# A change to a kernel

A Trainium2 kernel in raw Bass. Each change is traced through the code before it is run; then its result is given, and at the end why.

## The inputs

From the reference program:

~~~python
D_MODEL = 1024
BATCH = 1
SEQ = 2048
DEPTH = 1
CHUNK = 64
RMS_EPS = 1e-6
GDN_HEADS = 8
GDN_DK = 128
GDN_DV = 128
GDN_CONV = 4
SWA_HEADS = 16
SWA_KV_HEADS = 2
SWA_HEAD_DIM = 64
SWA_WINDOW = 128
SWA_BAND_CHUNKS = SWA_WINDOW // CHUNK
REL_BUCKETS = 32
REL_MAX_DIST = 128
GDN_QK_W = GDN_HEADS * GDN_DK
GDN_V_W = GDN_HEADS * GDN_DV
GDN_CONV_CH = 2 * GDN_QK_W + GDN_V_W
SWA_Q_W = SWA_HEADS * SWA_HEAD_DIM
SWA_KV_W = SWA_KV_HEADS * SWA_HEAD_DIM
IN_SPLITS = (GDN_QK_W, GDN_QK_W, GDN_V_W, GDN_HEADS, GDN_HEADS, GDN_V_W,
             SWA_Q_W, SWA_KV_W, SWA_KV_W, SWA_Q_W, D_MODEL, D_MODEL)
D_IN = sum(IN_SPLITS)
SPLIT_POINTS = tuple(int(v) for v in np.cumsum(IN_SPLITS)[:-1])
kernel_name = "hybrid_gdn_swa_sink_gated_merge"
_drawn_inputs = setup_inputs
def setup_inputs(seed: int = 0) -> dict:
    key = jax.random.key(seed)
    ks = jax.random.split(key, 14)
    f32 = jnp.float32
    nrm = jax.random.normal
    x = nrm(ks[0], (BATCH, SEQ, D_MODEL), f32)
    norm_w = 1.0 + 0.02 * nrm(ks[1], (DEPTH, D_MODEL), f32)
    w_in = nrm(ks[2], (DEPTH, D_MODEL, D_IN), f32) * D_MODEL ** -0.5
    conv_w = nrm(ks[3], (DEPTH, GDN_CONV, GDN_CONV_CH), f32) * GDN_CONV ** -0.5
    a_log = jnp.log(jax.random.uniform(ks[4], (DEPTH, GDN_HEADS), f32, minval=1.0, maxval=16.0))
    dt = jnp.exp(jax.random.uniform(ks[5], (DEPTH, GDN_HEADS), f32,
                                    minval=math.log(1e-3), maxval=math.log(1e-1)))
    dt_bias = dt + jnp.log(-jnp.expm1(-dt))
    gdn_norm_w = 1.0 + 0.02 * nrm(ks[6], (DEPTH, GDN_DV), f32)
    attn_sinks = nrm(ks[7], (DEPTH, SWA_HEADS), f32)
    w_o_a = nrm(ks[8], (DEPTH, GDN_V_W, D_MODEL), f32) * GDN_V_W ** -0.5
    w_o_b = nrm(ks[9], (DEPTH, SWA_Q_W, D_MODEL), f32) * SWA_Q_W ** -0.5
    w_out = nrm(ks[10], (DEPTH, D_MODEL, D_MODEL), f32) * D_MODEL ** -0.5
    rel_bias = 0.5 * nrm(ks[11], (REL_BUCKETS, SWA_HEADS), f32)
    final_norm_w = 1.0 + 0.02 * nrm(ks[12], (D_MODEL,), f32)
    return {"x": x, "norm_w": norm_w, "w_in": w_in, "conv_w": conv_w, "a_log": a_log,
            "dt_bias": dt_bias, "gdn_norm_w": gdn_norm_w, "attn_sinks": attn_sinks,
            "w_o_a": w_o_a, "w_o_b": w_o_b, "w_out": w_out, "rel_bias": rel_bias,
            "final_norm_w": final_norm_w}
def setup_inputs(seed=0):
    import zlib
    import numpy as np
    out = dict(_drawn_inputs(seed))
    spreads = {}
    factors = {'norm_w': 4.999, 'gdn_norm_w': 8.0, 'attn_sinks': 8.0, 'final_norm_w': 2.887}
    for name, (base, spread) in spreads.items():
        noise = np.random.default_rng([zlib.crc32(name.encode()), seed]).standard_normal(out[name].shape)
        drawn = base * np.exp(spread * noise) if base else spread * noise
        out[name] = __import__('jax').numpy.asarray(drawn.astype(out[name].dtype))
    for name, factor in factors.items():
        out[name] = (out[name] * factor).astype(out[name].dtype)
    return out
~~~

## The kernel

This version passes the check below. Parts that the changes do not touch are left out, as marked.

~~~python
from contextlib import ExitStack
import numpy as np
import concourse.bass as bass
from concourse import mybir
P = 128
D = 1024
KT = D // P
SEQ = 2048
TB = 512
NB = SEQ // TB
NT = TB // P
H = 8
CH = 64
NC = TB // CH
DH = 64
CONV = 4
TILE = KT * P
EPS = 1e-6
# ... lines 19 to 25 left out
SLOTS = 3
# ... lines 27 to 31 left out
IDENT, UPTO, AFTER, NEGSTRICT, ONES = range(5)
# ... lines 33 to 44 left out
USES = tile_uses()
USE = {use: n for n, use in enumerate(USES)}
WEIGHTS = list(dict.fromkeys((kind, i) for kind, _, i in USES))
WEIGHT = [WEIGHTS.index((kind, i)) for kind, _, i in USES]
# ... lines 49 to 61 left out
        self.eng, self.sem, self.base, self.k = eng, sem, base, 0
# ... lines 63 to 70 left out
def build_program(nc, x, w_tiles, norm_w, gdn_norm_w, decay_bias, step_const, bias, final_w, masks, saved, out):
    with ExitStack() as ctx:
        def sb(name, shape, dt=F32):
            return ctx.enter_context(nc.sbuf_tensor(name, shape, dt))
        def sem(name, n=None):
            if n is None:
                return ctx.enter_context(nc.semaphore(name))
            return [ctx.enter_context(nc.semaphore(f"{name}{i}")) for i in range(n)]
        hT_hi = sb("hT_hi", [P, KT, TB], F32R)
        hT_lo = sb("hT_lo", [P, KT, TB], F32R)
        oa_hi = sb("oa_hi", [P, H, TB], F32R)
        oa_lo = sb("oa_lo", [P, H, TB], F32R)
        ob_hi = sb("ob_hi", [P, H, TB], F32R)
        ob_lo = sb("ob_lo", [P, H, TB], F32R)
        w_raw = sb("w_raw", [P, 2, TILE])
        w_sl = sb("w_sl", [P, SLOTS, 2, TILE], F32R)
        area1 = sb("area1", [P, 7 * TB])
        area2 = sb("area2", [P, 15 * TB])
        kb = sb("kb", [P, CH + TB])
        vb = sb("vb", [P, CH + TB])
        vwin = sb("vwin", [P, NC, P])
        zraw = sb("zraw", [P, 3, CONV - 1 + TB])
        hist = sb("hist", [P, H, 3, CONV - 1])
        za = sb("za", [P, 2, TB])
        zb = sb("zb", [P, 2, TB])
# ... lines 96 to 101 left out
        mk = sb("mk", [P, 5, P])
        after_r = sb("after_r", [P, P], F32R)
# ... lines 104 to 106 left out
        fw = sb("fw", [P, D])
        bias_sb = sb("bias_sb", [P, 2, 2, P])
        stc = sb("stc", [P, 2, 3 * CONV + 1])
        nw = sb("nw", [P, KT])
        gnw = sb("gnw", [P, 1])
        db = sb("db", [P, 2, H])
        nea = sb("nea", [P, H])
        ba = sb("ba", [P, NT, 2 * H])
        pa = sb("pa", [P, 6, NT, H])
        sc_all = sb("sc_all", [P, 5, NT, H])
# ... lines 117 to 123 stand in the diff
        qo = sb("qo", [P, 2, NT])
        rqo = sb("rqo", [P, 2, NT])
        kn = sb("kn", [P, NT])
        rk2 = sb("rk2", [P, NT])
# ... lines 128 to 139 left out
        qkv = area1[:, 0:6 * TB].rearrange("p (r i t) -> p r i t", r=2, i=3)
        def scratch(i, n=1):
            return area2[:, i * TB:(i + n) * TB]
        def chunks(ap):
            return ap.rearrange("p (t c) -> p t c", t=NT)
        g_up = [gu[:, 0, :, :], gu[:, 1, :, :]]
        dec = chunks(scratch(1))
        dec_u = chunks(scratch(2))
        dec_n = chunks(scratch(3))
# ... lines 149 to 151 left out
        p_sb = [blocks(area2[:, 4 * TB:4 * TB + NT * CH]), blocks(area2[:, 4 * TB + NT * CH:5 * TB])]
        z_sb = p_sb[0]
        ptt = chunks(scratch(5))
        od = blocks(area2[:, 6 * TB:6 * TB + NT * CH])
        t11 = blocks(area2[:, 6 * TB + NT * CH:7 * TB])
        tt = chunks(scratch(8))
        junk_q, junk_k = chunks(scratch(4)), chunks(scratch(9))
        attn = dec
        kd = chunks(scratch(11))
        vr = chunks(scratch(12))
        o_sb = chunks(scratch(13))
        ez = [scratch(10), scratch(14)]
        lg = dec_n
        pts = dec_u
# ... lines 166 to 172 stand in the diff
        gate += [area1[:, i * TB:(i + 1) * TB] for i in (3, 4, 5)] + [scratch(i) for i in range(8, 15)]
        bank = [ctx.enter_context(nc.psum_tensor(f"bank{i}", [P, TB], F32)) for i in range(8)]
        def bch(i):
            return bank[i][:, :].rearrange("p (t c) -> p t c", t=NT)
        def pv(b):
            return b[:, 0:NT * CH].rearrange("p (t c) -> p t c", t=NT)
        const_in = sem("const_in")
        zeroed = sem("zeroed")
        const_ready = sem("const_ready")
        raw_in = sem("raw_in", 2)
        hi_ready = sem("hi_ready")
        lo_ready = sem("lo_ready")
        w_saved = sem("w_saved", SLOTS)
# ... lines 186 to 196 stand in the diff
        h_lo = sem("h_lo")
        ba_done = sem("ba_done")
        ba_read = sem("ba_read")
        vwin_t = sem("vwin_t")
# ... lines 201 to 215 left out
        ot_read = sem("ot_read")
# ... lines 217 to 272 left out
        x2_landed = sem("x2_landed")
        res_half = sem("res_half")
        res_ready = sem("res_ready")
        y_ssq = sem("y_ssq")
# ... lines 277 to 282 stand in the diff
        act_pro = sem("act_pro")
        DVE_PRO, DVE_HEAD, DVE_PROJ, ACT_PRO = 12, 20, 10, 3
        def after(eng, s, n):
            if n > 0:
                eng.wait_ge(s, n)
        block = ctx.enter_context(nc.Block())
        @block.sync
        def _(sp):
# ... lines 291 to 296 stand in the diff
                s, f = n % SLOTS, WEIGHT[n]
                if FRESH[n]:
                    sp.wait_ge(lo_ready, f + 1)
                    sp.dma_start(saved[f], w_sl[:, s, :, :].rearrange("p a n -> p (a n)").bitcast(F32)).then_inc(w_saved[s], 16)
                    if f + 2 < TILES:
                        load_raw(f + 2)
                else:
                    if FRESH[n - SLOTS]:
                        sp.wait_ge(w_saved[s], 16 * saves(n - SLOTS))
                    first = WEIGHT.index(f)
                    sp.wait_ge(w_saved[first % SLOTS], 16 * saves(first))
                    sp.wait_ge(tile_done, n - SLOTS + 1)
                    sp.dma_start(w_sl[:, s, :, :].rearrange("p a n -> p (a n)").bitcast(F32), saved[f]).then_inc(w_in[s], 16)
        @block.gpsimd
        def _(pool):
# ... lines 312 to 318 left out
            def low_part(n):
                f, s = WEIGHT[n], n % SLOTS
# ... lines 321 to 323 left out
            fresh = iter([n for n in range(len(USES)) if FRESH[n]])
            def low(count):
                for _ in range(count):
                    for n in [next(fresh, None)]:
                        if n is not None:
                            low_part(n)
            def power(dst, src, n, src_ready, value, ready):
                pool.wait_ge(src_ready, value)
                pool.tensor_tensor(dst, src, half[:, 0:n], ALU.pow).then_inc(ready, 1)
            def decays(h, n1):
                pool.wait_ge(sc_ready, n1)
                pool.wait_ge(g_split, (n1 - 1) // H + 1)
                for up, g in zip(g_up, (g_hi[:, :, :].bitcast(F32), g_lo[:, :, :])):
                    ins = pool.tensor_tensor(up, mk[:, UPTO:UPTO + 1, :].to_broadcast([P, NT, P]),
                                             g[:, :, h, None].to_broadcast([P, NT, P]), ALU.mult)
                ins.then_inc(gup_ready, 1)
            def head(h, n1, last):
                power(rk[:, :], ssk[:, :], NT, ssk_ready, n1, rk_ready)
                pool.wait_ge(dec_ready, n1)
                pool.tensor_tensor(dec_n, dec, mk[:, NEGSTRICT:NEGSTRICT + 1, :].to_broadcast([P, NT, P]),
# ... lines 344 to 346 left out
                    pool.wait_ge(dec_done, n1)
                    decays(h + 1, n1 + 1)
                low(2)
# ... lines 350 to 358 stand in the diff
                decays(0, b * H + 1)
                if b == 0:
                    low(SLOTS)
                for h in range(H):
                    head(h, b * H + h + 1, h == H - 1)
                low(GATE_TILES - FILL_GATES - SLOTS - 1)
                if b + 1 < NB:
# ... lines 366 to 383 stand in the diff
                if n >= SLOTS and FRESH[n - SLOTS]:
                    act.wait_ge(w_saved[s], 16 * saves(n - SLOTS))
                act.activation(w_sl[:, s, 0, :], w_raw[:, f % 2, :], ACT.Copy).then_inc(hi_ready, 1)
            def product(n):
                act.wait_ge(tile_done, n + 1)
            def rounds(n):
                return n + SLOTS < len(USES) and FRESH[n + SLOTS]
# ... lines 391 to 415 stand in the diff
                ch = Chain(act, act_pro, b * ACT_PRO)
                product(n)
                act.activation(ba_t, bank[bank_of(n)][:, :], ACT.Copy).then_inc(z_read[bank_of(n)], 1)
# ... lines 419 to 421 left out
                ch.inc(act.activation(kb[:, 0:CH], kb[:, TB:TB + CH], ACT.Copy))
                ch.link(act.activation(vb[:, 0:CH], vb[:, TB:TB + CH], ACT.Copy))
                product(n + 1)
                act.activation(kb[:, CH:CH + TB], bank[bank_of(n + 1)][:, :], ACT.Copy).then_inc(z_read[bank_of(n + 1)], 1)
                refill(n + 1)
                yield
                act.wait_ge(pre_exp, b1)
# ... lines 429 to 431 left out
                act.activation(vb[:, CH:CH + TB], bank[bank_of(n + 2)][:, :], ACT.Copy).then_inc(z_read[bank_of(n + 2)], 1)
                act.wait_ge(sp_in, b1)
# ... lines 434 to 436 left out
                for v, bk in enumerate((7, 6)):
                    act.wait_ge(vwin_t, b * 2 + v + 1)
                    act.activation(vwin[:, v * NT:(v + 1) * NT, :], bch(bk), ACT.Copy).then_inc(vwin_ready, 1)
                yield
                act.wait_ge(cums, b1)
                act.activation(sc_all[:, EGC:ETAIL + 1, :, :].rearrange("p q t h -> p (q t h)"),
                               bank[7][:, 0:3 * NT * H], ACT.Exp).then_inc(ecums, 1)
                assert ch.k == ACT_PRO
                yield
            def project(b, h):
                par, n1, n = h % 2, b * H + h + 1, USE["head", b, h * HEAD_TILES]
# ... lines 448 to 450 left out
                act.dma_start(bias_sb[:, par, :, :], bias[n1 - 1]).then_inc(step_in, 16)
# ... lines 452 to 454 left out
                def conv_in(i):
                    bk = bank_of(n + i)
                    product(n + i)
                    act.activation(zraw[:, i, CONV - 1:], bank[bk][:, :], ACT.Copy).then_inc(z_read[bk], 1)
# ... lines 459 to 477 left out
                bk = bank_of(n + 3)
# ... lines 479 to 481 left out
                act.activation(qbd[DH:P, :, CH:P], zq[DH:P], ACT.Copy, scale=DH ** -0.5).then_inc(z_read[bk], 1)
# ... lines 483 to 487 left out
                for i in (3, 4):
                    product(n + i + 1)
                    act.wait_ge(silu_ready[i - 2], n1)
                    act.activation(ez[i % 2], bank[bank_of(n + i + 1)][:, :], ACT.Tanh, scale=0.5).then_inc(tanh_z[i], 1)
                    refill(n + i + 1)
                    yield
            def gates(b, js):
                for j in js:
                    n = USE["gate", b, j]
                    product(n)
                    act.activation(gate[j], bank[bank_of(n)][:, :], ACT.Tanh, scale=0.5).then_inc(z_read[bank_of(n)], 1)
# ... lines 499 to 506 left out
            def head(par, n1, fill):
                n4, n6 = ((n1 - 1) * i for i in (NT, LEVELS + 1))
                sc = scs[:, par, :, :]
                def squares(dst, src, ready, i, junk):
                    act.wait_ge(tr_done[i], n1)
                    for t in range(NT):
                        ins = act.activation(junk[:, t, :], src[:, t, :], ACT.Square,
                                             accum_out=dst[:, t:t + 1])
# ... lines 515 to 519 left out
                def p_copy(l):
                    act.wait_ge(p_done, n6 + (l + 1))
                    if l:
                        act.activation(p_sb[l % 2], pv(bank[5]), ACT.Copy).then_inc(p_ready, 1)
                    else:
                        for lo, hi in HALVES:
                            act.activation(p_sb[0][lo:hi], bch(5)[lo:hi, :, lo:hi], ACT.Copy)
                        act.activation(od[CH:P], bch(5)[CH:P, :, 0:CH], ACT.Copy).then_inc(p_ready, 1)
# ... lines 528 to 546 left out
                def softmax_exp(g):
                    act.wait_ge(nmx_ready[g], n1)
                    for t in range(NT):
                        act.activation(lg[:, t, :], lg[:, t, :], ACT.Exp, bias=nmx[:, t:t + 1],
                                       accum_out=psum_row[:, t:t + 1])
                    act.activation(esink[:, :], nmx[:, :], ACT.Exp, bias=sink).then_inc(exp_ready[g], 1)
                def probs_copy(g):
                    act.wait_ge(prt_done[g], n1)
                    act.activation(pts, bch(4), ACT.Copy).then_inc(pts_ready[g], 1)
# ... lines 556 to 562 left out
                act.activation(t11[0:CH], bch(7)[0:CH, :, 0:CH], ACT.Copy).then_inc(t11_ready, 1)
                def state(t):
# ... lines 565 to 568 left out
                    act.activation(y_sb[:, t % 2, :], bank[5][:, 0:P], ACT.Copy).then_inc(y_ready, 1)
# ... lines 570 to 588 left out
            pro = prologue(0)
            next(pro)
            next(pro)
            next(pro)
            first = project(0, 0)
            next(first)
            next(pro)
            next(first)
            next(first)
            next(pro)
            for _ in first:
                pass
            for b in range(NB):
                b1 = b + 1
                for h in range(H):
                    gen = project(b, h + 1) if h + 1 < H else last_fill(b)
                    def fill(n):
                        for _ in range(n):
                            next(gen, None)
                    head(h % 2, b * H + h + 1, fill)
                more = b + 1 < NB
                if more:
                    act.wait_ge(ot_done, b1 * H)
                    load_x(b1)
                for j in range(FILL_GATES, GATE_TILES):
                    for _ in gates(b, (j,)):
# ... lines 615 to 620 stand in the diff
                        h_high(b1, 2 * c + 1)
                    n = USE["ya", b, c]
                    if rounds(n):
                        product(n)
                        refill(n)
                if more:
                    act.wait_ge(xt_done, (b + 2) * KT)
                act.dma_start(y_out, x[b]).then_inc(x2_landed, 16)
                for c in range(KT):
                    n = USE["yb", b, c]
# ... lines 631 to 634 left out
                    act.activation(oa_hi[:, c, :], gate[2 * c], ACT.Copy, scale=0.5).then_inc(m_hi, 1)
                pro = prologue(b1) if more else iter(())
                next(pro, None)
                next(pro, None)
                next(pro, None)
                for i in range(OUT_TILES):
                    n = USE["out", b, i]
                    if rounds(n):
                        product(n)
# ... lines 644 to 661 stand in the diff
            def copy(dst, src):
                return dve.tensor_scalar(dst, src, 1.0, None, ALU.mult)
            def norm_x(j):
# ... lines 665 to 696 stand in the diff
                dve.wait_ge(ba_done, b1)
                dve.tensor_copy(ba[:, :, :], bch(6)[:, :, 0:2 * H]).then_inc(ba_read, 1)
                dve.wait_ge(ba_read, b1)
                y = pa[:, 0, :, :]
                ch.inc(dve.tensor_tensor(y, ba[:, :, H:2 * H], db[:, 1:2, :].to_broadcast([P, NT, H]), ALU.add))
# ... lines 702 to 704 left out
                dve.wait_ge(exps, b1)
                e, w = pa[:, 3, :, :], pa[:, 4, :, :]
                dve.tensor_scalar(w, e, 1.0, None, ALU.add).then_inc(sp_in, 1)
                dve.wait_ge(sp_in, b1)
                ch.link(dve.tensor_scalar(pa[:, 5, :, :], w, -1.0, None, ALU.add))
# ... lines 710 to 713 left out
                ch.link(dve.tensor_tensor(y, y, e, ALU.add))
                ch.link(dve.tensor_scalar(pa[:, 2, :, :], pa[:, 2, :, :], 1.0, None, ALU.add))
                ch.link(dve.reciprocal(sc_all[:, BETA, :, :], pa[:, 2, :, :]))
                dve.wait_ge(lns, b1)
                ch.link(dve.tensor_tensor(y, y, pa[:, 1, :, :], ALU.add))
                dve.tensor_tensor(sc_all[:, G, :, :], y, nea[:, None, :].to_broadcast([P, NT, H]), ALU.mult).then_inc(g_ready, 1)
                dve.wait_ge(g_ready, b1)
# ... lines 721 to 727 left out
            def project(b, h):
                par, n1, hh, n = h % 2, b * H + h + 1, h, USE["head", b, h * HEAD_TILES]
                ch = Chain(dve, dve_proj, (n1 - 1) * DVE_PROJ)
                def silu(i, z, dst, ready):
                    dve.wait_ge(tanh_z[i], n1)
                    dve.scalar_tensor_tensor(dst, ez[i % 2], 1.0, z, ALU.add, ALU.mult).then_inc(ready, 1)
                    yield
                after(dve, head_dve_done, n1 - 2)
                after(dve, ot_done, n1 - 2)
                if h:
                    scalars(b, h)
                ch.inc(copy(zraw[:, :, 0:CONV - 1], hist[:, hh, :, :]))
                dve.wait_ge(step_in, n1 * 32)
                for i in range(3):
                    dve.wait_ge(z_read[bank_of(n + i)], reads_before(n + i) + 1)
                    ch.sync()
                    acc = qkv[:, par, i, :]
                    ch.inc(dve.tensor_scalar(acc, zraw[:, i, 0:TB], stc[:, par, CONV * i:CONV * i + 1], None, ALU.mult))
                    yield
                    for k in range(1, CONV):
                        ch.sync()
                        ins = dve.scalar_tensor_tensor(acc, zraw[:, i, k:k + TB], stc[:, par, CONV * i + k:CONV * i + k + 1],
                                                       acc, ALU.mult, ALU.add)
                        if k < CONV - 1:
                            ch.inc(ins)
                            yield
                        else:
                            ins.then_inc(conv_ready[i], 1)
                    if i == 2:
                        copy(hist[:, hh, :, :], zraw[:, :, TB:TB + CONV - 1]
                             ).then_inc(zraw_free, 1)
                        dve.wait_ge(zraw_free, n1)
                    yield
                    yield from silu(i, acc, acc, silu_ready[i])
                for i, dst in ((3, za), (4, zb)):
                    slot = bank_of(n + i + 1)
                    yield from silu(i, bank[slot][:, :], dst[:, par, :], z_read[slot])
                assert ch.k == DVE_PROJ, ch.k
            def head(b, hh, fill):
# ... lines 767 to 775 left out
                dve.tensor_scalar(ssk[:, :], ssq[:, 1, :], 4 * EPS, None, ALU.add).then_inc(ssk_ready, 1)
# ... lines 777 to 804 left out
                def level(l):
# ... lines 806 to 808 left out
                    if l > 1:
                        dve.wait_ge(tt_ready, n5 + l - 1)
                        dve.tensor_tensor(ptt[:, :, CH:P], bch(6)[:, :, CH:P], ptt[:, :, CH:P], ALU.add).then_inc(tt_ready, 1)
# ... lines 812 to 834 left out
                def quotient(g):
# ... lines 836 to 838 left out
                    dve.tensor_tensor(lg, lg, rden[:, :, None].to_broadcast([P, NT, P]), ALU.mult).then_inc(prob_ready[g], 1)
                def gated(g):
# ... lines 841 to 843 left out
                    dve.tensor_tensor(zb[:, par, part], bank[3][:, 0:NT * CH], zb[:, par, part], ALU.mult).then_inc(pv_read[g], 1)
# ... lines 845 to 863 left out
                for t in range(NT):
# ... lines 865 to 871 left out
                    dve.scalar_tensor_tensor(s_cur[:, (t + 1) % 2, :], s_cur[:, t % 2, :], sc[:, EGL, t:t + 1], bank[6][:, 0:P],
                                             ALU.mult, ALU.add).then_inc(s_ready, 1)
                    dve.wait_ge(ay_done, n4 + (t + 1))
                    dve.wait_ge(o1_ready, n4 + (t + 1))
                    dve.tensor_tensor(o_sb[:, t, :], bank[7][:, 0:P], o1_sb[:, t % 2, :], ALU.add).then_inc(o_ready, 1)
# ... lines 877 to 887 left out
                dve.tensor_scalar(qo[:, 1, :], qo[:, 1, :], 1.0 / (P * P), EPS, ALU.mult, ALU.add).then_inc(qo_ready, 1)
# ... lines 889 to 896 left out
                dve.tensor_tensor(o_sb, o_sb, fo[:, :, None].to_broadcast([P, NT, P]), ALU.mult).then_inc(on_ready, 1)
# ... lines 898 to 901 left out
                dve.scalar_tensor_tensor(zat, bank[4][:, :], gnw[:, 0:1], zat, ALU.mult, ALU.mult).then_inc(ot_read, 1)
                dve.wait_ge(ot_read, n1)
# ... lines 904 to 913 left out
            for b in range(NB):
                b1 = b + 1
                more = b + 1 < NB
                for h in range(H):
                    gen = project(b, h + 1) if h + 1 < H else iter(())
                    def fill(n):
                        for _ in range(n):
                            next(gen, None)
                    head(b, h, fill)
                if more:
                    norm_x(b1)
                for c in range(KT):
                    if more and c < KT // 2:
                        h_scaled(b1, 2 * c)
                        h_scaled(b1, 2 * c + 1)
                    n, g = USE["ya", b, c], USE["gate", b, 2 * c]
                    dve.wait_ge(z_read[bank_of(g)], reads_before(g) + 1)
                    dve.wait_ge(tile_done, n + 1)
                    dve.scalar_tensor_tensor(gate[2 * c], gate[2 * c], 1.0, bank[bank_of(n)][:, :], ALU.add, ALU.mult
                                             ).then_inc(z_read[bank_of(n)], 1)
                    if more and c < KT // 2:
                        h_low(b1, 2 * c)
                        h_low(b1, 2 * c + 1)
# ... lines 937 to 940 left out
                for c in range(KT):
                    n, g = USE["yb", b, c], USE["gate", b, 2 * c + 1]
                    dve.wait_ge(z_read[bank_of(g)], reads_before(g) + 1)
                    dve.wait_ge(tile_done, n + 1)
                    dve.scalar_tensor_tensor(gate[2 * c + 1], gate[2 * c + 1], 1.0, bank[bank_of(n)][:, :], ALU.add, ALU.mult
                                             ).then_inc(z_read[bank_of(n)], 1)
                    dve.wait_ge(z_read[bank_of(n)], reads_before(n) + 1)
                    dve.tensor_tensor(gate[2 * c], gate[2 * c], gate[2 * c + 1], ALU.add).then_inc(merged_ready, 1)
                    dve.wait_ge(merged_ready, b * KT + c + 1)
                    if c:
                        merged_low(c - 1)
                merged_low(KT - 1)
                if more:
# ... lines 954 to 968 stand in the diff
                for t in range(NT):
                    ins = dve.scalar_tensor_tensor(y_out[:, t, :], y_out[:, t, :], sty[:, 4 + t:5 + t], fw[:, :], ALU.mult, ALU.mult)
                ins.then_inc(y_ready2, 1)
                for _ in first:
                    pass
        @block.tensor
        def _(pe):
            def split_mm(dst, a_hi, a_lo, b_hi, b_lo, first, last):
                pe.matmul(dst, a_hi, b_hi, start=first, stop=False)
                pe.matmul(dst, a_hi, b_lo, start=False, stop=False)
                return pe.matmul(dst, a_lo, b_hi, start=False, stop=last)
            def weights(n):
                if FRESH[n]:
# ... lines 982 to 1009 stand in the diff
                pe.wait_ge(z_read[bank_of(USE["pro", b, 2])], reads_before(USE["pro", b, 2]) + 1)
                pe.wait_ge(ba_read, b + 1)
                for g, bk in enumerate((7, 6)):
                    for t in range(NT):
                        c = (g * NT + t) * CH
                        ins = pe.transpose(bank[bk][:, t * P:(t + 1) * P], vb[:, c:c + P], ident)
                    ins.then_inc(vwin_t, 1)
            def beta_decay(b):
                pe.wait_ge(z_read[bank_of(USE["pro", b, 0])], reads_before(USE["pro", b, 0]) + 1)
                pe.wait_ge(h32_ready, (b + 1) * KT)
                for t in range(NT):
                    ins = pe.transpose(bank[6][:, t * P:(t + 1) * P], ba_t[:, t * P:(t + 1) * P], ident)
                ins.then_inc(ba_done, 1)
            def sum_decays(b):
# ... lines 1024 to 1026 left out
                for i, m in enumerate((UPTO, ONES, AFTER)):
                    ins = pe.matmul(bank[7][:, i * NT * H:(i + 1) * NT * H], mk[:, m, :], gs, start=True, stop=True)
                ins.then_inc(cums, 1)
            def project(b, h):
                for k in range(HEAD_TILES):
                    yield from gemm_steps(USE["head", b, h * HEAD_TILES + k], hT_hi, hT_lo)
            def gates(b):
                for j in range(FILL_GATES):
                    yield from gemm_steps(USE["gate", b, j], hT_hi, hT_lo)
            def head(b, par, n1, fill):
# ... lines 1037 to 1044 left out
                pe.matmul(bank[5][:, :], after_r[:, :], g_up[0].rearrange("p t c -> p (t c)"), start=True, stop=False)
                pe.matmul(bank[5][:, :], after_r[:, :], g_up[1].rearrange("p t c -> p (t c)"), start=False, stop=True
# ... lines 1047 to 1142 left out
                for t in range(NT):
                    c = slice(t * P, (t + 1) * P)
                    pe.wait_ge(s_ready if t else s0_ready, n4 + t if t else n1)
                    pe.matmul(bank[5][:, 0:P], k[:, c], s_cur[:, t % 2, :], start=True, stop=True).then_inc(ks_done, 1)
# ... lines 1147 to 1150 left out
                    pe.matmul(bank[2][:, 0:P], q[:, c], s_cur[:, t % 2, :], start=True, stop=True).then_inc(qs_done, 1)
# ... lines 1152 to 1155 left out
                    pe.matmul(bank[5][:, 0:P], tt[:, t, :], r_sb[:, :], start=True, stop=True).then_inc(y_done, 1)
# ... lines 1157 to 1160 left out
                    pe.matmul(bank[6][:, 0:P], kd[:, t, :], y_sb[:, t % 2, :], start=True, stop=True).then_inc(ds_done, 1)
                    if t:
                        pe.wait_ge(o_ready, n4 + t)
                    pe.matmul(bank[7][:, 0:P], attn[:, t, :], y_sb[:, t % 2, :], start=True, stop=True).then_inc(ay_done, 1)
# ... lines 1165 to 1168 left out
                pe.wait_ge(o1_ready, n4 + NT)
                pe.wait_ge(pv_read[1], n1)
                pe.wait_ge(pts_ready[1], n1)
                pe.wait_ge(on_ready, n1)
# ... lines 1173 to 1187 stand in the diff
                if i == KT - 1:
                    values_window(0)
                elif i == 2 * KT - 1:
                    sum_decays(0)
            for b in range(NB):
                more = b + 1 < NB
# ... lines 1194 to 1196 left out
                for h in range(H):
                    gen = project(b, h + 1) if h + 1 < H else gates(b)
                    def fill(n):
                        for _ in range(n):
                            next(gen, None)
                    head(b, h % 2, b * H + h + 1, fill)
# ... lines 1203 to 1215 stand in the diff
                if more:
                    n = USE["pro", b + 1, 0]
                    pe.wait_ge(h_hi, (b + 2) * KT)
                    pe.wait_ge(h_lo, (b + 2) * KT)
                    gemm(n, hT_hi, hT_lo)
                    gemm(n + 1, hT_hi, hT_lo)
                    beta_decay(b + 1)
                    gemm(n + 2, hT_hi, hT_lo)
                for half_n in range(2):
                    for q in range(NT):
                        n = USE["out", b, half_n * NT + q]
                        s = n % SLOTS
                        weights(n)
                        if half_n == 0:
                            pe.wait_ge(m_hi, b * KT + 2 * q + 2)
                            pe.wait_ge(m_lo, b * KT + 2 * q + 2)
                        for t in range(NT):
                            if half_n and q == 0 and t == 0 and more:
                                pe.wait_ge(vwin_ready, (b + 2) * 2)
                                pe.wait_ge(ecums, b + 2)
                            if half_n and q == 0 and t == 2:
                                pe.wait_ge(res_half, b + 1)
                            for kk in range(2):
                                k = 2 * q + kk
                                c = slice(t * P, (t + 1) * P)
# ... lines 1241 to 1246 stand in the diff
                                values_window(b + 1)
                            elif q == 1:
                                sum_decays(b + 1)
                if more:
                    for _ in project(b + 1, 0):
                        pass
OUT_BANKS = ((2, 3, 4, 5), (6, 7, 2, 3))
# ... lines 1254 to 1260 left out
def kernel(x, norm_w, w_in, conv_w, a_log, dt_bias, gdn_norm_w, attn_sinks, w_o_a, w_o_b, w_out, rel_bias, final_norm_w):
# ... lines 1262 to 1268 left out
    at = np.cumsum([0, D, D, D, H, H, D, D, 2 * DH, 2 * DH, D, D, D])
# ... lines 1270 to 1274 left out
    pair = np.arange(D).reshape(2, H, DH).transpose(1, 0, 2).reshape(-1)
    qb, z_b, wob = qb[:, pair], z_b[:, pair], w_o_b[0][pair]
    ba_w = np.concatenate([b_a, a_a, np.zeros((D, P - 2 * H), f32)], axis=1)
# ... lines 1278 to 1284 left out
    for n in range(2):
        for q in range(NT):
            m = w_out[0][2 * q * P:(2 * q + 2) * P, n * TB:(n + 1) * TB]
            tiles.append(m.reshape(2, P, TB).transpose(1, 0, 2).reshape(P, TILE))
# ... lines 1289 to 1294 left out
    bias = np.empty((NB, H, P, 2, P), f32)
# ... lines 1296 to 1298 left out
    bias = bias.reshape(NB * H, P, 2, P)
# ... lines 1300 to 1303 left out
    ins = {
        "x": xb,
        "w_tiles": w_tiles,
        "norm_w": norm_w[0].reshape(KT, P).T,
        "gdn_norm_w": gdn_norm_w[0][:, None],
        "decay_bias": np.broadcast_to(np.stack([a_log[0], dt_bias[0]])[None], (P, 2, H)),
# ... lines 1310 to 1326 left out
~~~

## The check

Each version is built for the chip and then run in the instruction-level simulator with its race detector on. The run must end, and the outputs must be finite and agree with the reference within bounds. A version can fail by a data race, a semaphore race, a deadlock, NaN or inf, wrong values, a read of memory that it has not written, or a refusal by the build. The simulator fills memory that was never written with NaN and refuses most reads of bytes that still belong to an earlier tile. The race detector takes semaphore waits and drains, with what follows from them, as order. Queue order serves between TensorE's matmuls and transposes, except in the row-tile case below; on another engine it does not order a compute instruction's write after an earlier compute instruction's read, whatever the distance. It also counts as data races, when nothing orders them, two engines on one PSUM bank and 32-partition quadrant, reads included; two matmuls from different row tiles of one tiling mode into one bank and quadrant; and two Pool instructions in which different Q7 cores both read or both write the same 16 partitions, the cores being counted from each operand's start partition. A wait on an engine's compute instruction covers its earlier compute instructions. Most reads of SBUF or PSUM bytes last written under another tensor's name are refused, padding included.

## Change 1, to the kernel above

~~~diff
--- before.py
+++ after.py
@@ -117,7 +117,7 @@
         scs = sb("scs", [P, 2, 5, NT])
         half = sb("half", [P, 8])
         st4 = sb("st4", [P, 12])
-        sty = sb("sty", [P, 12])
+        sty = sb("sty", [P, 16])
         ssq = sb("ssq", [P, 2, NT])
         ssk = sb("ssk", [P, NT])
         rk = sb("rk", [P, NT])
@@ -166,7 +166,10 @@
         x_sb = area2[:, 0:8 * TB].rearrange("p (t c) -> p t c", t=NT)
         y_out = x_sb
         junk_y = area2[:, 8 * TB:10 * TB]
-        junk_x = zraw[:, :, :].rearrange("p i t -> p (i t)")[:, 0:D]
+        zflat = zraw[:, :, :].rearrange("p i t -> p (i t)")
+        junk_x = zflat[:, 0:D]
+        diag_x = chunks(zflat[:, 0:TB])
+        rstd_x = zflat[:, D:D + TB]
         h32 = [za[:, 1, :], zb[:, 1, :]]
         ba_t = zraw[:, :, :].rearrange("p i t -> p (i t)")[:, 0:TB]
         gate = [area1[:, i * TB:(i + 1) * TB] for i in (0, 1, 2, 6)] + [za[:, 0, :], zb[:, 0, :]]
@@ -186,11 +189,14 @@
         w_in = sem("w_in", SLOTS)
         tile_done = sem("tile_done")
         z_read = sem("z_read", 2)
-        x_landed = sem("x_landed")
+        x_landed = sem("x_landed", NT)
+        fw_in = sem("fw_in")
         x_ssq = sem("x_ssq")
         x_mean = sem("x_mean")
         x_rstd = sem("x_rstd")
-        x_normed = sem("x_normed")
+        x_diag = sem("x_diag")
+        bc_done = sem("bc_done")
+        bc_ready = sem("bc_ready")
         xt_done = sem("xt_done")
         h32_ready = sem("h32_ready")
         h_hi = sem("h_hi")
@@ -277,6 +283,14 @@
         y_mean = sem("y_mean")
         y_rstd = sem("y_rstd")
         y_ready2 = sem("y_final")
+        out_part = sem("out_part")
+        half_added = sem("half_added")
+        row_added = sem("row_added")
+        row_ssq = sem("row_ssq")
+        row_sum = sem("row_sum")
+        row_mean = sem("row_mean")
+        row_rstd = sem("row_rstd")
+        row_final = sem("row_final")
         y_stored = sem("y_stored")
         dve_init, dve_pro, dve_proj, dve_head = sem("dve_init"), sem("dve_pro"), sem("dve_proj"), sem("dve_head")
         dve_out = sem("dve_out")
@@ -291,6 +305,8 @@
             def load_raw(f):
                 after(sp, lo_ready, f - 1)
                 sp.dma_start(w_raw[:, f % 2, :], w_tiles[f]).then_inc(raw_in[f % 2], 16)
+            for t in (2, 3):
+                sp.dma_start(x_sb[:, t, :], x[0][:, t, :]).then_inc(x_landed[t], 16)
             load_raw(0)
             load_raw(1)
             for n in range(len(USES)):
@@ -350,9 +366,9 @@
                 power(rqo[:, :, :].rearrange("p a t -> p (a t)"), qo[:, :, :].rearrange("p a t -> p (a t)"), 2 * NT,
                       qo_ready, n1, rqo_ready)
                 low(2)
+            power(st4[:, 4:8], st4[:, 8:12], NT, x_mean, 1, x_rstd)
             low(SLOTS)
-            power(st4[:, 4:8], st4[:, 8:12], NT, x_mean, 1, x_rstd)
-            pool.wait_ge(const_in, 16 * 6)
+            pool.wait_ge(const_in, 16 * 4)
             low(HEAD_TILES)
             for b in range(NB):
                 after(pool, y_stored, b * 16)
@@ -366,18 +382,21 @@
                     power(st4[:, 4:8], st4[:, 8:12], NT, x_mean, b + 2, x_rstd)
                 if b == 0:
                     low(TILES)
-                power(sty[:, 4:8], sty[:, 8:12], NT, y_mean, b + 1, y_rstd)
+                if b + 1 < NB:
+                    power(sty[:, 4:8], sty[:, 8:12], NT, y_mean, b + 1, y_rstd)
+                else:
+                    for t in range(NT):
+                        power(sty[:, 4 + t:5 + t], sty[:, 8 + t:9 + t], 1, row_mean, t + 1, row_rstd)
         @block.scalar
         def _(act):
-            def load_x(j):
-                act.dma_start(x_sb, x[j]).then_inc(x_landed, 16)
-            load_x(0)
+            def load_x(j, ts=range(NT)):
+                for t in ts:
+                    act.dma_start(x_sb[:, t, :], x[j][:, t, :]).then_inc(x_landed[t], 16)
+            load_x(0, (0, 1))
             act.dma_start(mk[:, :, :], masks).then_inc(const_in, 16)
             act.dma_start(nw[:, :], norm_w).then_inc(const_in, 16)
             act.dma_start(gnw[:, :], gdn_norm_w).then_inc(const_in, 16)
             act.dma_start(db[:, :, :], decay_bias).then_inc(const_in, 16)
-            act.dma_start(bias_sb[:, 0, :, :], bias[0]).then_inc(const_in, 16)
-            act.dma_start(fw[:, :], final_w).then_inc(const_in, 16)
             def high_part(n):
                 f, s = WEIGHT[n], n % SLOTS
                 act.wait_ge(raw_in[f % 2], 16 * (f // 2 + 1))
@@ -391,25 +410,31 @@
             def refill(n):
                 if rounds(n):
                     high_part(n + SLOTS)
-            for n in range(SLOTS):
-                high_part(n)
             def square_x(j):
-                act.wait_ge(x_landed, (j + 1) * 16)
                 after(act, zraw_free, j * H)
                 for t in range(NT):
+                    act.wait_ge(x_landed[t], (j + 1) * 16)
                     act.activation(junk_x, x_sb[:, t, :], ACT.Square, accum_out=st4[:, t:t + 1]).then_inc(x_ssq, 1)
                     act.wait_ge(x_ssq, j * NT + (t + 1))
+            def rstd_rows(j):
+                act.wait_ge(bc_done, j + 1)
+                act.activation(rstd_x, bank[7][:, :], ACT.Copy).then_inc(bc_ready, 1)
             def h_high(j, k):
                 if j:
                     act.wait_ge(tile_done, USE["gate", j - 1, GATE_TILES - 1] + 1)
                 act.wait_ge(h32_ready, j * KT + k + 1)
                 act.activation(hT_hi[:, k, :], h32[k % 2], ACT.Copy).then_inc(h_hi, 1)
             square_x(0)
-            act.wait_ge(const_in, 16 * 6)
+            high_part(0)
+            high_part(1)
+            rstd_rows(0)
+            for k in range(KT):
+                h_high(0, k)
+            high_part(2)
+            act.wait_ge(const_in, 16 * 4)
             act.wait_ge(zeroed, 6)
             act.activation(nea[:, :], db[:, 0, :], ACT.Exp).then_inc(const_ready, 1)
-            for k in range(KT):
-                h_high(0, k)
+            act.dma_start(fw[:, :], final_w).then_inc(fw_in, 16)
             def prologue(b):
                 n = USE["pro", b, 0]
                 b1 = b + 1
@@ -615,6 +640,8 @@
                         pass
                     if more and j == FILL_GATES + 2:
                         square_x(b1)
+                if more:
+                    rstd_rows(b1)
                 for c in range(KT):
                     if more and c < KT // 2:
                         h_high(b1, 2 * c)
@@ -644,18 +671,31 @@
                         refill(n)
                     if i < 2:
                         next(pro, None)
+                if not more:
+                    for t in range(NT):
+                        act.wait_ge(half_added, t + 1)
+                        act.activation(junk_y[:, 0:TB], y_out[:, t, 0:TB], ACT.Square, accum_out=sty[:, 12 + t:13 + t]).then_inc(row_ssq, 1)
+                        act.wait_ge(row_ssq, t + 1)
+                    for t in range(NT):
+                        act.wait_ge(row_added, t + 1)
+                        act.activation(junk_y[:, TB:D], y_out[:, t, TB:D], ACT.Square, accum_out=sty[:, t:t + 1]).then_inc(row_ssq, 1)
+                        act.wait_ge(row_ssq, NT + t + 1)
+                    for t in range(NT):
+                        act.wait_ge(row_final, t + 1)
+                        act.dma_start(out[b][:, t, :], y_out[:, t, :]).then_inc(y_stored, 16)
+                    break
                 act.wait_ge(res_ready, b1)
                 for t in range(NT):
                     act.activation(junk_y, y_out[:, t, :], ACT.Square, accum_out=sty[:, t:t + 1]).then_inc(y_ssq, 1)
                     act.wait_ge(y_ssq, b * NT + (t + 1))
-                first = project(b1, 0) if more else iter(())
+                first = project(b1, 0)
                 for _ in range(4):
                     next(first, None)
                 act.wait_ge(y_ready2, b1)
                 act.dma_start(out[b], y_out).then_inc(y_stored, 16)
                 for _ in first:
                     pass
-            act.wait_ge(y_stored, NB * 16)
+            act.wait_ge(y_stored, (NB - 1 + NT) * 16)
         @block.vector
         def _(dve):
             dve.wait_ge(zeroed, 6)
@@ -665,32 +705,32 @@
                 dve.wait_ge(x_ssq, (j + 1) * NT)
                 dve.tensor_scalar(st4[:, 8:12], st4[:, 0:4], 1.0 / D, EPS, ALU.mult, ALU.add).then_inc(x_mean, 1)
                 dve.wait_ge(x_rstd, j + 1)
-                for t in range(NT):
-                    ins = dve.tensor_scalar(x_sb[:, t, :], x_sb[:, t, :], st4[:, 4 + t:5 + t], None, ALU.mult)
-                ins.then_inc(x_normed, 1)
+                dve.tensor_tensor(diag_x, mk[:, IDENT:IDENT + 1, :].to_broadcast([P, NT, P]),
+                                  st4[:, 4:8, None].to_broadcast([P, NT, P]), ALU.mult).then_inc(x_diag, 1)
             def h_scaled(j, k):
                 kk = j * KT + k
                 dve.wait_ge(xt_done, kk + 1)
+                dve.wait_ge(bc_ready, j + 1)
                 if k >= 2:
                     dve.wait_ge(h_hi, kk - 1)
                     dve.wait_ge(h_lo, kk - 1)
-                dve.tensor_scalar(h32[k % 2], bank[2 + k % 6][:, :], nw[:, k:k + 1], None, ALU.mult).then_inc(h32_ready, 1)
+                dve.scalar_tensor_tensor(h32[k % 2], bank[2 + k % 5][:, :], nw[:, k:k + 1], rstd_x, ALU.mult, ALU.mult).then_inc(h32_ready, 1)
             def h_low(j, k):
                 kk = j * KT + k
                 dve.wait_ge(h_hi, kk + 1)
                 dve.wait_ge(h32_ready, kk + 1)
                 dve.tensor_tensor(hT_lo[:, k, :], h32[k % 2], hT_hi[:, k, :].bitcast(F32), ALU.subtract).then_inc(h_lo, 1)
+            dve.wait_ge(const_in, 16 * 4)
+            dve.tensor_scalar(after_r[:, :], mk[:, AFTER, :], 1.0, None, ALU.mult).then_inc(dve_init, 1)
             norm_x(0)
-            dve.wait_ge(const_in, 16 * 6)
-            dve.wait_ge(const_ready, 1)
-            dve.tensor_scalar(nea[:, :], nea[:, :], -1.0, None, ALU.mult).then_inc(dve_init, 1)
-            dve.wait_ge(dve_init, 1)
-            dve.tensor_scalar(after_r[:, :], mk[:, AFTER, :], 1.0, None, ALU.mult).then_inc(dve_init, 1)
             for k in range(0, KT, 2):
                 h_scaled(0, k)
                 h_scaled(0, k + 1)
                 h_low(0, k)
                 h_low(0, k + 1)
+            dve.wait_ge(const_ready, 1)
+            dve.tensor_scalar(nea[:, :], nea[:, :], -1.0, None, ALU.mult).then_inc(dve_init, 1)
+            dve.wait_ge(dve_init, 2)
             def prologue(b):
                 b1 = b + 1
                 ch = Chain(dve, dve_pro, b * DVE_PRO)
@@ -954,15 +994,49 @@
                     prologue(b1)
                     scalars(b1, 0)
                 dve.wait_ge(x2_landed, b1 * 16)
+                if not more:
+                    def add(t, half_n, added):
+                        half_row = y_out[:, t, half_n * TB:(half_n + 1) * TB]
+                        dve.tensor_tensor(half_row, bank[OUT_BANKS[half_n][t]][:, :], half_row, ALU.add).then_inc(added, 1)
+                    def mean(t):
+                        dve.wait_ge(row_ssq, NT + t + 1)
+                        dve.tensor_tensor(sty[:, t:t + 1], sty[:, t:t + 1], sty[:, 12 + t:13 + t], ALU.add).then_inc(row_sum, 1)
+                        dve.wait_ge(row_sum, t + 1)
+                        dve.tensor_scalar(sty[:, 8 + t:9 + t], sty[:, t:t + 1], 1.0 / D, EPS, ALU.mult, ALU.add).then_inc(row_mean, 1)
+                    def final(t):
+                        dve.wait_ge(row_rstd, t + 1)
+                        dve.scalar_tensor_tensor(y_out[:, t, :], y_out[:, t, :], sty[:, 4 + t:5 + t], fw[:, :], ALU.mult, ALU.mult
+                                                 ).then_inc(row_final, 1)
+                    dve.wait_ge(fw_in, 16)
+                    dve.wait_ge(tile_done, USE["out", b, NT - 1] + 1)
+                    for t in range(NT):
+                        add(t, 0, half_added)
+                        if t == 1:
+                            dve.wait_ge(half_added, 2)
+                    for t in range(NT):
+                        if t < NT - 1:
+                            dve.wait_ge(out_part, t + 1)
+                        else:
+                            dve.wait_ge(tile_done, USE["out", b, 2 * NT - 1] + 1)
+                        add(t, 1, row_added)
+                        if t:
+                            mean(t - 1)
+                        if t > 1:
+                            final(t - 2)
+                    mean(NT - 1)
+                    final(NT - 2)
+                    final(NT - 1)
+                    break
                 for half_n in range(2):
                     dve.wait_ge(tile_done, USE["out", b, half_n * NT + NT - 1] + 1)
                     for t in range(NT):
                         half_row = y_out[:, t, half_n * TB:(half_n + 1) * TB]
                         ins = dve.tensor_tensor(half_row, bank[OUT_BANKS[half_n][t]][:, :], half_row, ALU.add)
                     ins.then_inc(res_ready if half_n else res_half, 1)
-                first = project(b1, 0) if more else iter(())
+                first = project(b1, 0)
                 for _ in range(4):
                     next(first, None)
+                dve.wait_ge(fw_in, 16)
                 dve.wait_ge(y_ssq, b1 * NT)
                 dve.tensor_scalar(sty[:, 8:12], sty[:, 0:4], 1.0 / D, EPS, ALU.mult, ALU.add).then_inc(y_mean, 1)
                 dve.wait_ge(y_rstd, b1)
@@ -982,28 +1056,31 @@
                     pe.wait_ge(lo_ready, WEIGHT[n] + 1)
                 else:
                     pe.wait_ge(w_in[n % SLOTS], 16 * loads(n))
-            def gemm_steps(n, v_hi, v_lo, arriving=False):
+            def gemm_steps(n, v_hi, v_lo):
                 s, bk = n % SLOTS, bank_of(n)
                 weights(n)
                 after(pe, z_read[bk], reads_before(n))
                 for k in range(KT):
-                    if arriving:
-                        pe.wait_ge(h_hi, k + 1)
-                        pe.wait_ge(h_lo, k + 1)
                     c = slice(k * P, (k + 1) * P)
                     last = split_mm(bank[bk][:, :], w_sl[:, s, 0, c], w_sl[:, s, 1, c], v_hi[:, k, :], v_lo[:, k, :], k == 0, k == KT - 1)
                     if k == KT - 1:
                         last.then_inc(tile_done, 1)
                     yield
-            def gemm(n, v_hi, v_lo, arriving=False):
-                for _ in gemm_steps(n, v_hi, v_lo, arriving):
+            def gemm(n, v_hi, v_lo):
+                for _ in gemm_steps(n, v_hi, v_lo):
                     pass
             ident = mk[:, IDENT, :]
+            def rstd_broadcast(j):
+                pe.wait_ge(x_diag, j + 1)
+                pe.matmul(bank[7][:, :], mk[:, ONES, :], diag_x.rearrange("p t c -> p (t c)"), start=True, stop=True
+                          ).then_inc(bc_done, 1)
             def transpose_x(j, k):
-                bk = 2 + k % 6
-                if k >= 6:
-                    pe.wait_ge(h32_ready, j * KT + k - 5)
+                bk = 2 + k % 5
+                if k >= 5:
+                    pe.wait_ge(h32_ready, j * KT + k - 4)
                 for t in range(NT):
+                    if k == 0:
+                        pe.wait_ge(x_landed[t], (j + 1) * 16)
                     ins = pe.transpose(bank[bk][:, t * P:(t + 1) * P], x_sb[:, t, k * P:(k + 1) * P], ident)
                 ins.then_inc(xt_done, 1)
             def values_window(b):
@@ -1173,15 +1250,23 @@
                 for t in range(NT):
                     ins = pe.transpose(bch(4)[:, t, :], o_sb[:, t, :], ident)
                 ins.then_inc(ot_done, 1)
-            pe.wait_ge(const_in, 16 * 6)
+            pe.wait_ge(const_in, 16 * 4)
             pe.wait_ge(zeroed, 6)
-            pe.wait_ge(x_normed, 1)
-            pe.wait_ge(dve_init, 2)
+            for k in range(5):
+                transpose_x(0, k)
+            rstd_broadcast(0)
+            pe.wait_ge(dve_init, 1)
+            n = USE["pro", 0, 0]
+            pair = (gemm_steps(n, hT_hi, hT_lo), gemm_steps(n + 1, hT_hi, hT_lo))
             for k in range(KT):
-                transpose_x(0, k)
-            n = USE["pro", 0, 0]
-            gemm(n, hT_hi, hT_lo, True)
-            gemm(n + 1, hT_hi, hT_lo)
+                if k < KT - 5:
+                    transpose_x(0, k + 5)
+                pe.wait_ge(h_hi, k + 1)
+                pe.wait_ge(h_lo, k + 1)
+                for steps in pair:
+                    next(steps)
+            for steps in pair:
+                next(steps, None)
             beta_decay(0)
             gemm(n + 2, hT_hi, hT_lo)
             for i, _ in enumerate(project(0, 0)):
@@ -1203,13 +1288,14 @@
                 for j in range(FILL_GATES, GATE_TILES):
                     gemm(USE["gate", b, j], hT_hi, hT_lo)
                     if more and j == GATE_TILES - 2:
-                        pe.wait_ge(x_normed, b + 2)
-                        for k in range(6):
+                        pe.wait_ge(ot_read, (b + 1) * H)
+                        for k in range(5):
                             transpose_x(b + 1, k)
+                        rstd_broadcast(b + 1)
                 pe.wait_ge(head_dve_done, (b + 1) * H)
                 for c in range(KT):
                     gemm(USE["ya", b, c], oa_hi, oa_lo)
-                    if more and c in (1, 2):
+                    if more and c < KT - 5:
                         transpose_x(b + 1, c + 5)
                 for c in range(KT):
                     gemm(USE["yb", b, c], ob_hi, ob_lo)
@@ -1241,6 +1327,8 @@
                                 wc = slice(kk * TB, (kk + 1) * TB)
                                 ins = split_mm(bank[OUT_BANKS[half_n][t]][:, :], oa_hi[:, k, c], oa_lo[:, k, c],
                                                w_sl[:, s, 0, wc], w_sl[:, s, 1, wc], k == 0, k == KT - 1)
+                            if not more and half_n and q == NT - 1 and t < NT - 1:
+                                ins.then_inc(out_part, 1)
                         ins.then_inc(tile_done, 1)
                         if more and half_n == 0:
                             if q == 0:
~~~

### Trace

1. The hunks in order.
- `sty` grows from 12 to 16 columns.
- `zraw` gains aliases: `diag_x` (flat columns 0..511) and `rstd_x` (1024..1535).
- Semaphores: `x_landed` becomes four, with `fw_in`, `x_diag`, `bc_done`, `bc_ready` and eight last-block ones (`out_part`, `half_added`, `row_*`) added; `x_normed` goes.
- Sync loads x rows 2, 3; Activation loads rows 0, 1.
- Pool: the first `power` moves ahead of `low(SLOTS)`; `const_in` counts to 4; four one-column powers in the last block.
- Activation: the `bias_sb` preload and early `fw` load go; `rstd_rows` is new; the startup order changes; the last block gets per-row squares and stores, then `break`.
- Vector: `norm_x` builds a diagonal; `h_scaled` multiplies by `rstd_x` from banks 2..6; the last block has its own add/mean/final, then `break`.
- PE: `rstd_broadcast` into bank 7, transposes over five banks, an interleaved `pair` of gemms, and `out_part` increments.

2. Does `rstd_x` fit, and is it written before use? `zraw` has 3·515 = 1545 columns per partition and the slice ends at 1536. Activation writes it after `bc_done` and Vector waits `bc_ready`. `diag_x` reuses `junk_x` columns; Vector first waits `x_ssq` for all four squares. The matmul reads 512 columns of it into one bank, 512 fp32, which the Trainium skill's PSUM page allows.

3. Does a later write to `zraw` hit a pending read? Project's `copy(zraw[:, :, 0:CONV - 1], ...)` touches columns 1030..1032, inside `rstd_x`. Vector's last reader is `h_scaled(0,7)`, and `h_low(0,7)` makes Vector wait `h32_ready` 8 before that. The `ba_t` write over `diag_x` follows `product(n)`, whose `tile_done` comes after the broadcast on PE. For block b1, `square_x` waits `zraw_free` b1·8. These are ordered.

4. Banks at start. Transposes k=0..4 fill banks 2..6; k=5 refills bank 2 after `h32_ready` ≥ 1, k=7 refills bank 4 after 3. Bank 7 is read by `rstd_rows`; the next PE writer of it, `values_window(0)`, comes after PE waited `h_hi` 8, which Activation issues after that read. `beta_decay` overwrites bank 6 after `h32_ready` 8. Vector's new `scalar_tensor_tensor` has one PSUM tensor, one SBUF tensor and a pointer scalar, so it has the one PSUM tensor input the PSUM page permits.

5. Startup waits. Pool's `power` needs `x_mean`, which needs the squares, which need only x rows. Activation does `high_part(0)`, `high_part(1)`, then waits `bc_done`; PE reaches the broadcast after five transposes, which need `x_landed`, `const_in` 64 and `zeroed`. Vector gives `x_diag` after Pool's `x_rstd`. The pair needs `lo_ready` 1 and 2, available from two high parts. `low(SLOTS)` blocks on the third until `h_high` ends; nothing in that chain needs it. `dve_init` 1 is now `after_r`, which PE waits for. No cycle shows. `const_in` counts mk, nw, gnw, db: 4·16. `fw_in` guards `fw`, and `bias_sb` is loaded by project under `step_in`.

6. Later blocks' prefetch. PE waits `ot_read` (b+1)·8 where it waited for `x_normed`. That covers Vector's reads of banks through bank 4, and `x_landed[t]` covers the x data. What Vector does in lines 904 to 913 is left out. `xt_done` (b+2)·8 still precedes the reload of `y_out`.

7. Last block on Vector, b=3, `more` false. `wait_ge(tile_done, USE["out", 3, 3] + 1)`, then `add(0,0)`..`add(3,0)`, each with `.then_inc(half_added, 1)`, and after t=1 a wait for `half_added` 2. Next `wait_ge(out_part, 1)` before `add(0,1)`. The branch ends in `break`.

8. What did the bypassed loop supply? It held `ins.then_inc(res_ready if half_n else res_half, 1)`. `res_ready` was awaited by Activation, after its own new `break`, so that wait goes too. For `res_half`, the waiter is on PE, in printed code between hunks and unchanged: `if half_n and q == 0 and t == 2: pe.wait_ge(res_half, b + 1)`. It has no `more` condition.

9. Count `res_half` by hand. Block 0: the Vector loop gives 1; PE waits for 1. Block 1: 2 against 2. Block 2: 3 against 3. Block 3: Vector takes the new branch, which increments `half_added`, `row_added`, `row_sum`, `row_mean` and `row_final`, and never `res_half`. It stays at 3 while PE waits for 4. No other printed line increments it.

10. Follow the stall. PE runs half 1, q=0, t=0 (bank 6) and t=1 (bank 7), then stops before t=2, which would overwrite bank 2. `out_part` is incremented only at q = 3 of half 1, so it stays 0. Vector finishes its four half-0 adds and stops at `wait_ge(out_part, 1)`. Activation completes four half-0 squares from `half_added` and stops at `row_added` 1; before that, any `product(n)` for a half-1 tile would stop it too. Pool stops at `row_mean` 1. No engine can move PE, and the stores of block 3 never go out.

11. Could the wait on `half_added` 2 in Vector stand in for it? It is a wait on Vector's own queue and increments nothing; PE does not wait on `half_added` in any printed line.

12. Remaining last-block details, briefly. `sty` columns 12..15 are written by the accumulators before `mean` reads them. `junk_y` overlies gate[9] and gate[10], whose reads precede `tile_done` of out tile 3 through `m_hi` and `m_lo`. `y_stored` totals 48 + 64 = 112, matching `(NB - 1 + NT) * 16`. Adds read banks 6, 7, 2 behind `out_part` while PE writes the next bank. These places are sound but never finish.

13. Weighing: the prologue rework looks ordered, and no earlier race was found in printed lines. The lost `res_half` increment is certain on every schedule: block 3's PE wait for 4 can only see 3. The forecast is a hang in the last block's output product.

Verdict before the run: it deadlocks (chance of passing: 3 in 100).

### Result

The version deadlocked.

~~~text
DeadlockException: Deadlock detected!
simulate(): machine quiescent with 58 timeline(s) still parked — deadlock:
  core 0 I-1240: parked on SemWait { wait: SyncWait { sync_type: semaphore, id: 113, ant_name: Some("tile_done"), wait_mode: sem_ge_imm, wait_value: Some(361), wait_reg: None }, receive_overhead_ns: 0 }
  core 0 I-13127: parked on SemWait { wait: SyncWait { sync_type: semaphore, id: 232, ant_name: Some("out_part"), wait_mode: sem_ge_imm, wait_value: Some(1), wait_reg: None }, receive_overhead_ns: 7 }
  core 0 I-1799: parked on SemWait { wait: SyncWait { sync_type: semaphore, id: 237, ant_name: Some("row_mean"), wait_mode: sem_ge_imm, wait_value: Some(1), wait_reg: None }, receive_overhead_ns: 35 }
[cut]
~~~

## Trying a fix

Steps 8 to 10 found this fault: `res_half` stays at 3 while PE waits for 4. In the cut message, Vector's `out_part` ≥ 1 and Pool's `row_mean` ≥ 1 are the parked waits step 10 predicts. PE must instead wait until the adds from banks 2 and 3 finish: `half_added` 2.

~~~diff
--- before.py
+++ after.py
@@ -1321,5 +1321,8 @@
                                 pe.wait_ge(ecums, b + 2)
                             if half_n and q == 0 and t == 2:
-                                pe.wait_ge(res_half, b + 1)
+                                if more:
+                                    pe.wait_ge(res_half, b + 1)
+                                else:
+                                    pe.wait_ge(half_added, 2)
                             for kk in range(2):
                                 k = 2 * q + kk
~~~

The first two half-0 adds read banks 2 and 3, exactly those that half 1 reuses from t = 2, and need only the earlier `tile_done`. Vector's own wait for `half_added` 2 orders increments 3 and 4 after the two that PE counts. Adds from banks 4 and 5 stay clear. The remaining risk is a fault the hang hid: the left-out lines 904 to 913 against the new prefetch, or an ordering in the per-row tail. Both look sound. Chance of passing: 88 in 100.

The patched version passed the check.

The run confirms that the wait for `half_added` 2 ends the stall and that the stall hid no second fault that the check finds; the patched version was not run on a chip. The patch cures the fault and gives up no part of the change. The forecast's "need only the earlier `tile_done`" is false: Vector also waits for `x2_landed` and `fw_in`. The cause's "must" is too strong: Vector could raise `res_half` after its second add. Its word on lines 904 to 913 was a guess.

## Why change 1 failed

The rule comes from the code: a wait for a count that no increment can reach never ends. Before the change, Vector ran `ins.then_inc(res_ready if half_n else res_half, 1)` in every block, which matched PE's unconditional wait. A chip would hang too, since the Trainium skill's page on debugging hangs names unsatisfiable semaphore waits as a cause.

The trace in hindsight. The forecast was right, and for the real cause. Step 8 decided it, by asking what the bypassed loop had supplied and finding the unconditional PE wait; step 9 did the count.

Step 6 left lines 904 to 913 open; the patched version keeps that prefetch unchanged and passed, so the check finds no fault there. Step 10's remark on `product(n)` depended on `FRESH`, whose definition is left out. Step 11 said that nothing printed makes PE wait on `half_added`; the repair adds exactly that wait.

To carry over. When a special last-iteration branch replaces a loop that increments semaphores, list every increment in the bypassed code and check that each waiter, including those in unchanged lines, still gets its count, or is skipped or redirected.
